# A change to a kernel

A Trainium2 kernel in raw Bass. Each change is traced through the code before it is run; then its result is given, and at the end why.

## The inputs

From the reference program:

~~~python
D_MODEL = 1024
BATCH = 1
SEQ = 512
DEPTH = 1
CHUNK = 64
Q_BLOCK = 128
NORM_EPS = 1e-6
MASK_VALUE = -1e30
TINY = 1e-30
MIX_WIDTH = D_MODEL
HGRN_HEADS = 4
HGRN_WIDTH = MIX_WIDTH // 4
HGRN_KEY_DIM = HGRN_WIDTH // HGRN_HEADS
HGRN_VAL_DIM = HGRN_WIDTH // HGRN_HEADS
POOL_WINDOWS = (2, 4, 8, 16)
POOL_GROUPS = len(POOL_WINDOWS)
POOL_WIDTH = MIX_WIDTH // 4
POOL_GROUP_DIM = POOL_WIDTH // POOL_GROUPS
FOX_HEADS = 8
FOX_WIDTH = MIX_WIDTH // 2
FOX_HEAD_DIM = FOX_WIDTH // FOX_HEADS
IN_WIDTHS = (HGRN_WIDTH, HGRN_WIDTH, HGRN_WIDTH, HGRN_WIDTH,
             POOL_WIDTH, POOL_WIDTH,
             FOX_WIDTH, FOX_WIDTH, FOX_WIDTH, FOX_WIDTH, FOX_HEADS)
IN_WIDTH = int(sum(IN_WIDTHS))
IN_SPLIT_POINTS = tuple(int(v) for v in np.cumsum(IN_WIDTHS)[:-1])
RWKV_HEAD = 64
RWKV_HEADS = D_MODEL // RWKV_HEAD
RWKV_DIM = RWKV_HEADS * RWKV_HEAD
DECAY_LORA = 64
ICLR_LORA = 64
GATE_LORA = 160
GN_EPS = 64e-5
RWKV_COLS = sum(RWKV_SPLIT)
NSA_HEAD = 64
CONV_W = 3
def setup_inputs(seed=0):
    out = dict(first_inputs(seed))
    for name, value in second_inputs(seed + 1).items():
        if name != "x":
            out[name + "_2"] = value
    return out
def setup_inputs(seed=0):
    import zlib
    import numpy as np
    out = dict(_drawn_inputs(seed))
    spreads = {}
    factors = {'rwkv_a0_2': 2.791, 'rwkv_ln_b_2': 4.801, 'cmp_pos_k_2': 8.0, 'ffn_conv_b_2': 4.124}
    for name, (base, spread) in spreads.items():
        noise = np.random.default_rng([zlib.crc32(name.encode()), seed]).standard_normal(out[name].shape)
        drawn = base * np.exp(spread * noise) if base else spread * noise
        out[name] = __import__('jax').numpy.asarray(drawn.astype(out[name].dtype))
    for name, factor in factors.items():
        out[name] = (out[name] * factor).astype(out[name].dtype)
    return out
~~~

## The kernel

This version passes the check below. Parts that the changes do not touch are left out, as marked.

~~~python
import concourse.bass as bass
from concourse import mybir
from contextlib import ExitStack
FP32 = mybir.dt.float32
FP32R = mybir.dt.float32r
ALU = mybir.AluOpType
ACT = mybir.ActivationFunctionType
AX = mybir.AxisListType
P = 128
T = 512
TT = T // P
D = 1024
# ... lines 13 to 28 left out
ARENA = 43200
PCOLS = {}
def _pack(names):
    at = 0
# ... lines 33 to 39 left out
RAW_AT = ARENA
# ... lines 41 to 45 left out
N_PCOLS = _pack([("pre_norm", KT), ("mix_pre", KT), ("ffn_pre", KT), ("hgrn_norm", 2), ("pool_scale", 2),
                 ("fox_bias", 1), ("mu_rkv", 24), ("mu_lora", 3), ("w0", KT), ("a0", KT), ("k_k", KT),
                 ("k_a", KT), ("r_k", KT), ("conv_w", 3 * 2 * FF_TILES), ("conv_b", 2 * FF_TILES)])
# ... lines 49 to 56 left out
def build_program(nc, d, x_saved, fc_saved, out):
    with ExitStack() as ctx:
        sems = {}
        def sem(name):
            if name not in sems:
                sems[name] = ctx.enter_context(nc.semaphore(name))
            return sems[name]
# ... lines 64 to 70 left out
        arena = nc.alloc_sbuf_tensor_at("arena", [P, ARENA], FP32, offset=start)
# ... lines 72 to 77 left out
        def view(at, *dims, of=arena):
            n = words(dims)
            v = of[:, at:at + n]
            if len(dims) == 2:
                v = v.rearrange("p (a b) -> p a b", a=dims[0])
            elif len(dims) == 3:
                v = v.rearrange("p (a b c) -> p a b c", a=dims[0], b=dims[1])
            elif len(dims) == 4:
                v = v.rearrange("p (a b c e) -> p a b c e", a=dims[0], b=dims[1], c=dims[2])
            return v
# ... lines 88 to 93 left out
        def params(name, k=0, parts=P):
            at = PCOLS[name][0] + k
            return par[0:parts, at:at + 1]
# ... lines 97 to 113 left out
        at = S0 + 4096
# ... lines 115 to 150 left out
        assert at <= ARENA, at
        oa_t = named("oa_t", S0, KT, T, dtype=FP32)
        norm_2 = view(S0 + 16384, TT, D)
        at = S0 + 4096
# ... lines 155 to 164 left out
        b_h, k_h = view(at + 2048, 2, T), view(at + 3072, 2, T)
        at += 4096
        v_tok, b_tok, k_tok = (view(at + 1024 * n, TT, 256) for n in range(3))
        at += 3072
        bonus, last_p, kk_stat = (view(at + 16 * n, 16) for n in range(3))
        at += 48
        gram, ba = view(at, TT, 4, 192), view(at + 3072, TT, 4, DH)
        pw_even, invt, e_late, inv = (view(at + 4096 + 1024 * n, TT, 4, DH) for n in range(4))
        mid = view(3072, TT, 4, DH)
        pw_odd, pwt = inv, mid
        m_all, s_all, s_part = (view(at + 4096 + 1024 * n, 2, 2, TT, DH) for n in (0, 2, 3))
        s_all = s_all.rearrange("p a b c v -> p (a b c v)").rearrange("p (m n v) -> p m n v", n=2, v=DH)
        br, ka, kr = (gram[:, :, :, n * DH:(n + 1) * DH] for n in range(3))
        r_q, k_q, v_q, lw_q, b_q, pm_q, pi_q, pp_q, av_q, kk_q, t1_q, t2_q = (
            view(1024 * n if n < 4 else at + 1024 * (n - 4), 2, T) for n in range(12))
        x_a, w_a = view(0, TT, 4, P), view(2048, TT, 4, P)
        e_m = [view(2048, TT, 4, DH), e_late]
# ... lines 182 to 193 stand in the diff
        ob_hi, ob_lo = named("ob_hi", at, KT, T), named("ob_lo", at + 4096, KT, T)
        at += 4096
        k_s, k_w = view(at, 2, T), view(at + 1024, 2, T)
        tab = view(at + 2048, 2, 2, T)
        v_both = view(at + 4096, 2, TT, 256)
        v_s, v_w = v_both[:, 0], v_both[:, 1]
        at += 6144
        xk, xv = view(at, 5, 8, 32), view(at + 2048, 5, 8, 32)
        nsa_prob = view(at, 8, T)
        at += 4096
        gates, gl_w = view(at, TT, 3, 16), named("gate_w", at + 192, KT, 48, dtype=FP32)
        gl_hi, gl_lo = named("gate_w_hi", at + 576, KT, 48), named("gate_w_lo", at + 192, KT, 48)
        at += 960
        w1k, w1v = view(at, 16, P), view(at + 2048, 16, P)
        nsa_pt = view(at, 8, T)
# ... lines 209 to 224 left out
        assert at <= ARENA, at
        nsa_o = view(0, KT, T)
        oa_hi, oa_lo = named("oa_hi", 0, KT, T), named("oa_lo", S0, KT, T)
        at = S0 + 12288
# ... lines 229 to 237 left out
        at = S0 + 2 * FF_TILES * T
# ... lines 239 to 300 left out
        J = {}
        def job(*key):
            J[key] = total[0]
            total[0] += 1
        def twice(q, *kinds):
            for kind in kinds:
                for n in range(2):
                    job(q, kind, n)
        for q in range(4):
            if q == 0:
                job(q, "k", 0)
            twice(q, "decay", "a")
            job(q, "k", 1)
            job(q, "r", 0)
            job(q, "ss")
# ... lines 316 to 323 stand in the diff
                for x in range(2):
                    job(q, "gram", c, x)
            twice(q, "tv")
            for lev, kinds in enumerate((("pa",), ("pa", "pd"), ("pa", "pd"))):
                for g in range(2):
                    for kind in kinds:
                        job(q, kind, g, lev)
                if lev == 0:
                    job(q, "bonus")
            for g in range(2):
                job(q, "pd", g, 3)
                job(q, "x0", g)
            for g in range(2):
                job(q, "mu", g, 0)
            twice(q, "ta")
            for g in range(2):
                job(q, "my", g, 0)
            for g in range(2):
# ... lines 342 to 347 stand in the diff
                for z in range(2):
                    job(q, "e", g, z)
            job(q, "g", 0)
            twice(q, "s")
            job(q, "g", 1)
            if q < 3:
                job(q + 1, "k", 0)
            twice(q, "y")
            job(q, "st")
        jobs("kcvc", 4)
        twice(3, "out")
        for n in range(8):
            job("q", n)
            for key in ((), ("hidden", 0), ("hidden", 1), ("blocks", 0), ("blocks", 1), ("gates", 0), ("gates", 1), ())[n:n + 1]:
                if key:
# ... lines 363 to 383 left out
        def ra(q, kind, n=0):
            return J[q, kind, n]
# ... lines 386 to 468 left out
        for q in range(4):
            for m, kind in ((1, "k"), (0, "r"), (2, "v")):
                channels(ra(q, kind), (0, cols(w2, 1024 * m + 256 * q, 1024 * m + 256 * q + 256)),
                         apart=ra(q, kind, 1) - ra(q, kind))
# ... lines 473 to 580 left out
        mu_rest = stat[:, 224:251]
# ... lines 582 to 591 left out
        def _(sp):
            for i in range(TT):
                sp.dma_start(x_tok[:, i, :], d["x"][i * P:(i + 1) * P, :]).then_inc(x_in[i], 16)
            def load(name, pairs):
                for dst, src in pairs:
                    sp.dma_start(dst, src).then_inc(sem("loaded_" + name), 16)
            for n, loads in enumerate(uses):
                if n == RAW_SLOTS:
                    load("start", L_START)
                    load("hg", L_HG)
                if n == use_of[J[0, "r", 0]]:
                    sp.wait_ge(sem("x_ready"), TT + 1)
                    load("rwkv", L_RW)
                    sp.dma_start(x_saved.rearrange("(i p) c -> p i c", p=P), x_tok).then_inc(x_out, 16)
                if n == use_of[J["q", 2]]:
# ... lines 607 to 613 stand in the diff
                    sp.dma_start(fc_saved.rearrange("o (h t) -> (o h) t", h=FOX_HEADS), fc_sum[0:8, :]).then_inc(
                        sem("fc_saved"), 16)
                    sp.wait_ge(sem("fc_saved"), 16)
                    load("fc_first", L_FIRST)
                if n == use_of[base["y1"] + TT - 1] + 1:
                    for i in range(TT):
                        wait_full(sp, base["p1", "v"] + i)
                    load("fc_last", L_LAST)
                if n >= RAW_SLOTS:
                    wait_released(sp, [p for p in range(len(pieces)) if pieces[p][0] == n - RAW_SLOTS][-1])
                for dst, src in loads:
                    sp.dma_start(dst, src).then_inc(w_loaded[n % RAW_SLOTS], 16)
            for i in range(TT):
                for hf in range(2) if i == TT - 1 else (None,):
                    part = slice(0, D) if hf is None else slice(512 * hf, 512 * hf + 512)
                    sp.wait_ge(sem("result_ready"), i + 1 + (hf or 0))
                    sp.dma_start(out[i * P:(i + 1) * P, part], x_tok[:, i, part]).then_inc(sem("result_out"), 16)
            sp.wait_ge(sem("result_out"), 16 * (TT + 1))
        @block.tensor
        def _(pe):
# ... lines 634 to 883 left out
            def rwkv_out(q):
                pe.wait_ge(sem("rwkv_o_ready"), q + 1)
                for n in range(2):
                    transposes(J[q, "out", n], [y_q[:, c, n * P:(n + 1) * P] for c in range(TT)])
# ... lines 888 to 899 left out
            for q in range(4):
                for kind, half in (("decay", slice(0, 64)), ("a", slice(64, 128))):
                    for n in range(2):
                        j = J[q, kind, n]
                        c0 = (2 * q + n) * P
                        claim(pe, j)
                        fill(j, mm(ps(j), lora_w[half, c0:c0 + P], lo_wa[half, :]))
                to_channels(J[q, "k", 1], h_both)
                to_channels(J[q, "r", 0], h_both)
                pe.wait_ge(sem("kk_squares"), 2 * (q + 1))
                by_head(J[q, "ss"], t1_q)
                to_channels(J[q, "r", 1], h_both)
                w_v = take_piece()
                claim(pe, J[q, "v", 0])
                some_channels(J[q, "v", 0], w_v, range(3))
                pe.wait_ge(sem("kk_scale"), q + 1)
# ... lines 916 to 923 stand in the diff
                    for n in range(2):
                        transposes(J[q, kind, n], [src[:, n, i * P:(i + 1) * P] for i in range(TT)])
                pe.wait_ge(sem("operands_ready"), 2 * (q + 1))
                for x in range(2):
                    claim(pe, J[q, "low", x])
                for c in range(TT):
                    for n in range(2):
                        at_ = (2 * c + n) * DH
                        for x in range(2):
                            for z in both:
                                tok = slice(c * P + z.start, c * P + z.stop)
                                ins = mm(ps(J[q, "low", x])[z, at_:at_ + DH], a_r[both[x], n, c, 0, z], b_h[both[x], n, tok])
                            if c == TT - 1 and n == 1:
                                fill(J[q, "low", x], ins)
                for c in range(TT):
                    for x in range(2):
                        claim(pe, J[q, "gram", c, x])
                    for n in range(2):
                        for m, src in enumerate((b_h, k_h)):
                            at_ = 192 * n + DH * m
                            for x in range(2):
                                j = J[q, "gram", c, x]
                                for z in both:
                                    tok = slice(c * P + z.start, c * P + z.stop)
                                    if m:
                                        ins = mm(ps(j)[z, at_:at_ + P], src[both[x], n, tok], a_r[both[x], n, c, :, z])
                                    else:
                                        ins = mm(ps(j)[z, at_:at_ + DH], src[both[x], n, tok], a_r[both[x], n, c, 1, z])
                                if n == 1 and m == 1:
                                    fill(j, ins)
                pe.wait_ge(sem("mixed"), 3 + 6 * (q + 1))
                for n in range(2):
                    transposes(J[q, "tv", n], [v_q[:, n, c * P:(c + 1) * P] for c in range(TT)])
# ... lines 957 to 962 stand in the diff
                    pe.wait_ge(sem("powers_turned"), 6 * q + g + 3)
                    pair_of_tiles(J[q, "pa", g, 1], g, pwt, pw_odd)
                    pe.wait_ge(sem("inv_started"), 2 * q + g + 1)
                    pair_of_tiles(J[q, "pd", g, 1], g, pw_odd, invt)
                for g in range(2):
                    wait_read(pe, J[q, "pa", g, 1])
                    pe.wait_ge(sem("powers_turned"), 6 * q + g + 5)
                    pair_of_tiles(J[q, "pa", g, 2], g, pwt, pw_even)
                    wait_read(pe, J[q, "pd", g, 1])
                    pair_of_tiles(J[q, "pd", g, 2], g, pw_even, invt)
                pe.wait_ge(sem("v_centred"), q + 1)
                for g in range(2):
                    wait_read(pe, J[q, "pa", g, 2])
                    wait_read(pe, J[q, "pd", g, 2])
                    pair_of_tiles(J[q, "pd", g, 3], g, pw_odd, invt)
# ... lines 978 to 981 left out
                for g in range(2):
                    wait_read(pe, J[q, "pd", g, 3])
                    pe.wait_ge(sem("between_ready"), 4 * q + g + 1)
                    pair_of_tiles(J[q, "mu", g, 0], g, e_m[0], invt)
                for n in range(2):
                    transposes(J[q, "ta", n], [a_r[:, n, c, 0, :] for c in range(TT)])
                for g in range(2):
                    pe.wait_ge(sem("inv_turned"), 4 * q + g + 1)
                    wait_read(pe, J[q, "mu", g, 0])
                    pair_of_tiles(J[q, "my", g, 0], g, inv, mid)
                for g in range(2):
                    wait_read(pe, J[q, "my", g, 0])
                    pe.wait_ge(sem("between_ready"), 4 * q + g + 3)
                    pair_of_tiles(J[q, "mu", g, 1], g, e_m[1], invt)
                for g in range(2):
# ... lines 997 to 1002 stand in the diff
                    if c % 2 == 0:
                        wait_read(pe, J[q, "my", c // 2, 1])
                        wait_read(pe, J[q, "x0", c // 2])
                    j = J[q, "w", c]
                    claim(pe, j)
                    for h in range(4):
                        for z in both:
                            ins = mm(ps(j)[z, h * P:(h + 1) * P], invt[z, c, h, :], x_a[z, c, h, :])
                    fill(j, ins)
                for kind in ("tb", "tk"):
                    for n in range(2):
                        wait_read(pe, J[q, kind, n])
                for g in range(2):
                    for z in range(2):
# ... lines 1017 to 1108 left out
            rwkv_out(3)
# ... lines 1110 to 1204 left out
        def _(act):
# ... lines 1206 to 1230 left out
            def stream_to(j, ahead=1):
                while next_piece[0] < min(piece_of[j] + 1 + ahead, len(pieces)):
                    stream_more()
            def hi_of(name, o, i):
                run(o, i, ACT.Copy).then_inc(sem(name + "_hi"), 1)
            def norm_hi(n, gain):
                for k in range(KT):
                    j = base["n%d" % (n + 1)] + k
                    wait_full(act, j)
                    run(h_hi[:, k, :], ps(j), ACT.Copy, scale=params(gain, k)).then_inc(sem("h_hi"), 1)
# ... lines 1241 to 1304 left out
            for name in P1:
                j = base["p1", name]
                stream_to(j)
                kind, n = name.rstrip("0123456789"), int(name[-1]) if name[-1].isdigit() else 0
# ... lines 1309 to 1314 left out
                elif kind == "f":
# ... lines 1316 to 1321 left out
                elif kind == "i":
                    for i in range(TT):
                        copy_out(j + i, hv_tok[:, i, :], width=256)
                elif kind == "u":
                    copy_out(j, u_b[:, n, :])
                elif kind == "qc":
                    copy_out(j, q_c[:, n, :], scale=-DH ** -0.5)
                elif kind == "kc":
                    copy_out(j, k_c[:, n, :])
                elif kind == "fc":
                    wait_full(act, j)
                    read(j, run(fc_x[0:8, :], ps(j)[96:104, :], ACT.Identity, bias=params("fox_bias")[96:104]))
# ... lines 1334 to 1366 left out
            def mix_high():
                act.wait_ge(sem("mix_ready"), 2)
                for k in range(4):
                    hi_of("mix", mix_hi[:, k, :], mix_t[:, k, :])
# ... lines 1371 to 1375 left out
            for k in range(4, KT):
                act.wait_ge(sem("mix_ready"), 1 + k // 2)
                hi_of("mix", mix_hi[:, k, :], mix_t[:, k, :])
# ... lines 1379 to 1392 left out
                    squares(name, n, 0, i, junk)
                load_roots()
                stream_to(base[name] + 4, 0)
                for i in range(TT + 1):
                    if i < TT:
                        post_root(name, n, i, junk)
                    if xn is not None and i:
                        if i == TT:
                            stream_more()
                        if i < TT:
                            act.wait_ge(sem("x_ready"), (TT + 1) * n + i)
                            x_root(n + 1, i - 1, xn)
                        else:
                            last_x_root(n + 1, xn)
            residual("y1", 0, 8192, norm_2)
# ... lines 1408 to 1419 stand in the diff
            act.wait_ge(sem("rest_ready"), 1)
            for n in range(3):
                to_mix(base["lora"] + n, mu_rest[:, 24 + n:25 + n])
            act.wait_ge(sem("mixed"), 3)
            run(lo_wa[0:64, :], lo_wa[0:64, :], ACT.Tanh)
            run(lo_g1, lo_g1, ACT.Sigmoid)
            run(lo_g2, lo_g2, ACT.Sigmoid).then_inc(sem("lora_ready"), 1)
            def to_heads(j, o, n=DH):
                wait_full(act, j)
                read(j, run(o, ps(j)[:, 0:512].rearrange("p (h x) -> p h x", x=n), ACT.Copy))
            def to_pair(j, g, o):
                copy_out(j, o[:, 2 * g:2 * g + 2].rearrange("p c h x -> p (c h x)"))
            def rwkv_out(q):
                for n in range(2):
                    copy_out(J[q, "out", n], oa_t[:, 2 * q + n, :])
            def y_out(q):
                o = y_q.rearrange("p c (n x v) -> p c n x v", n=2, x=2)
                halves_ = (slice(0, DH), slice(DH, P))
                for x in range(2):
                    j = J[q, "y", x]
                    wait_full(act, j)
                    src = ps(j).rearrange("p (c n v) -> p c n v", c=TT, n=2)
                    if x == 0:
                        ins = run(o[:, :, :, x, :], src, ACT.Copy)
                    else:
                        for z in range(2):
                            ins = run(o[halves_[z], :, :, x, :], src[halves_[1 - z]], ACT.Copy)
# ... lines 1447 to 1453 stand in the diff
            for q in range(4):
                for kind, dst, bias in (("decay", lw_q, "w0"), ("a", av_q, "a0")):
                    for n in range(2):
                        j = J[q, kind, n]
                        wait_full(act, j)
                        read(j, run(dst[:, n, :], ps(j), ACT.Sigmoid, bias=params(bias, 2 * q + n)))
                act.wait_ge(sem("mixed"), 3 + 6 * q + 1)
                run(t1_q[:, 0, :], k_q[:, 0, :], ACT.Square, scale=params("k_k", 2 * q)).then_inc(sem("kk_squares"), 1)
                mix_of(q, "k", 1)
                stream_to(J[q, "r", 0])
                act.wait_ge(sem("mixed"), 3 + 6 * q + 2)
                run(t1_q[:, 1, :], k_q[:, 1, :], ACT.Square, scale=params("k_k", 2 * q + 1)).then_inc(sem("kk_squares"), 1)
                act.wait_ge(sem("decay_sums"), q + 1)
                run(pi_q, b_q, ACT.Exp, bias=stat[:, 33:34], scale=-LOG_DECAY)
                run(pp_q, pp_q, ACT.Exp, bias=stat[:, 32:33], scale=LOG_DECAY)
                run(last_p, b_q.rearrange("p n (c t) -> p (n c) t", t=CHUNK)[:, :, CHUNK - 1], ACT.Exp, scale=LOG_DECAY)
                run(pm_q, b_q, ACT.Exp, bias=stat[:, 32:33], scale=LOG_DECAY).then_inc(sem("decays_ready"), 1)
                mix_of(q, "r", 0)
                stream_to(J[q, "r", 1])
                if q:
                    root("gn", q - 1, stat[:, 56:72], stat[:, 56:72])
                wait_read(act, J[q, "ss"])
# ... lines 1476 to 1484 stand in the diff
                for kind, dst in (("tb", b_tok), ("tk", k_tok), ("tv", v_tok)):
                    for n in range(2):
                        j = J[q, kind, n]
                        wait_full(act, j)
                        read(j, run(dst[:, :, n * P:(n + 1) * P],
                                    ps(j).rearrange("p (c x) -> p c x", c=TT), ACT.Copy))
                for lev in range(3):
                    for g in range(2):
                        if lev < 2:
                            act.wait_ge(sem("powers_turned"), 6 * q + 2 * lev + g + 3)
                        to_pair(J[q, "pa", g, lev], g, pw_even if lev == 1 else pw_odd)
                    if lev == 0:
                        stream_to(ra(q + 1, "k") if q < 3 else base["kcvc"])
                for g in range(2):
                    to_heads(J[q, "x0", g], x_a[:, 2 * g:2 * g + 2, :, 0:DH].rearrange("p c h v -> p (c h) v"))
                for g in range(2):
                    to_pair(J[q, "mu", g, 0], g, mid)
                for n in range(2):
                    j = J[q, "ta", n]
                    wait_full(act, j)
                    read(j, run(x_a[:, :, 2 * n:2 * n + 2, DH:P],
                                ps(j).rearrange("p (c x k) -> p c x k", c=TT, x=2), ACT.Copy))
# ... lines 1507 to 1512 stand in the diff
                    copy_out(J[q, "g", g], g_q[:, 2 * g:2 * g + 2, :].rearrange("p c x -> p (c x)"))
                y_out(q)
                if q < 3:
                    mix_of(q + 1, "k", 0)
                    stream_to(J[q + 1, "k", 1])
                for x in range(2):
                    wait_read(act, J[q, "y", x])
                run(sq_q, y_q, ACT.Square).then_inc(sem("gn_squared"), 1)
            act.wait_ge(sem("gates_ready"), 4)
            root("gn", 3, stat[:, 56:72], stat[:, 56:72])
            for m, dst in enumerate((xk, xv)):
                for n in range(2):
                    j = base["kcvc"] + 2 * m + n
                    stream_to(j)
# ... lines 1527 to 1533 left out
            rwkv_out(3)
# ... lines 1535 to 1651 left out
        def _(pool):
            pool_step = sem("pool_step")
# ... lines 1654 to 1671 left out
                    after(pool.tensor_tensor(a[up, 16:528], b[up, 16:528], b[up, 14:526], ALU.add))
                    after(pool.tensor_copy(b[up, 16:528], a[up, 16:528]))
                else:
                    after(pool.tensor_tensor(a[:, 16:528], b[:, 16:528], b[:, 14:526], ALU.add))
                    after(pool.tensor_tensor(b[:, 16:528], a[:, 16:528], a[:, 12:524], ALU.add))
                    after(pool.tensor_tensor(a[up, 16:528], b[up, 16:528], b[up, 8:520], ALU.add))
                    after(pool.tensor_copy(b[up, 16:528], a[up, 16:528]))
                after(pool.tensor_tensor(b[:, 16:528], b[:, 16:528], inv_count[:, c, :], ALU.mult))
                pool.tensor_tensor(b[:, 16:528], b[:, 16:528], u_b[:, c, :], ALU.subtract).then_inc(sem("pooled"), 1)
            pool.wait_ge(sem("rest_ready"), 1)
            pool.memset(g2_b[0:96, :], 0.0)
            have(pool, "rwkv")
            def scale_output(q):
                pool.wait_ge(sem("gates_ready"), q + 1)
                pool.wait_ge(sem("y_scaled"), q + 1)
# ... lines 1687 to 1694 stand in the diff
                    wait_read(pool, J[q, "low", x])
                for g in range(2):
                    pool.tensor_tensor(part(pw_even, g), part(low, g), over(m_blk, 8), ALU.mult).then_inc(
                        sem("powers_started"), 1)
                for g in range(2):
                    pool.wait_ge(sem("powers_turned"), 6 * q + g + 1)
                    pool.tensor_tensor(part(invt, g), part(ba, g), over(m_one, 8), ALU.add).then_inc(sem("inv_started"), 1)
                wait_full(pool, J[q, "tv", 1])
                for m in range(2):
                    if m:
                        wait_full(pool, J[q, "bonus"])
# ... lines 1706 to 1711 stand in the diff
                    wait_read(pool, J[q, "tv", n])
                wait_read(pool, J[q, "bonus"])
                v16, t16 = (x.rearrange("p c (h v) -> p (c h) v", v=DH) for x in (v_tok, t3_q))
                after(pool.tensor_tensor(t16, v16, along(bonus, DH), ALU.mult))
                after(pool.tensor_tensor(t3_q, t3_q, over(ln_q[:, 1, :], TT), ALU.add))
                after(pool.tensor_tensor(t3_q, t3_q, g_q, ALU.mult))
                pool.tensor_tensor(g_q, g_q, over(ln_q[:, 0, :], TT), ALU.mult).then_inc(sem("gates_ready"), 1)
            scale_output(3)
        @block.vector
        def _(dve):
            dve_step = sem("dve_step")
            steps = [0]
            def mark(ins):
                ins.then_inc(dve_step, 1)
                steps[0] += 1
# ... lines 1727 to 1735 left out
            def stt(o, a, s, b, op0, op1):
                return dve.scalar_tensor_tensor(o, a, s, b, op0, op1)
# ... lines 1738 to 1747 left out
            def stream_to(j, ahead=1):
                while next_piece[0] < min(piece_of[j] + 1 + ahead, len(pieces)):
                    stream_more()
# ... lines 1751 to 1760 left out
            def norm_lo(n, gain):
                for k in range(KT):
# ... lines 1763 to 1765 left out
                    read(j, stt(h_lo[:, k, :], ps(j), params(gain, k), h_hi[:, k, :].bitcast(FP32),
                                ALU.mult, ALU.subtract))
            def residual(name, n, y, gain, done, xn=None):
# ... lines 1769 to 1778 left out
                for i in range(TT + 1):
                    if i < TT:
# ... lines 1781 to 1786 left out
                        for part in (lo, hi) if i == TT - 1 else (slice(0, D),):
                            stt(x_tok[:, i, part], y[:, i, part], pick(post_scale, i), x_tok[:, i, part],
# ... lines 1789 to 1800 left out
                    w, j = (tile_of(s) + 1) * P, order["S", s, n]
# ... lines 1802 to 1880 left out
            def state_take(c):
# ... lines 1882 to 1889 left out
                else:
# ... lines 1891 to 1893 left out
                    for n in range(2):
                        ins = stt(hg_state[:, c, n, :], hg_state[:, c - 1, n, :], stat[:, 24 + 4 * n + c:25 + 4 * n + c],
                                  hg_new[:, n, :], ALU.mult, ALU.add)
                    ins.then_inc(sem("hg_states"), 1)
            for name in P1:
# ... lines 1899 to 1906 left out
                if name == "f0":
                    wait_read(dve, base["p1", "fc0"])
                    stt(a8, x8, -1.0, x8, ALU.mult, ALU.max).then_inc(sem("fox_abs"), 1)
                elif name == "q0":
                    for n in range(2):
                        wait_read(dve, base["p1", f"f{n}"])
                    stt(hg_log, f_a, -1.0, f_a, ALU.mult, ALU.max).then_inc(sem("hg_abs"), 1)
# ... lines 1914 to 1917 left out
                elif name == "ga0":
                    stream_more()
                    dve.wait_ge(sem("hg_logs"), 1)
                    then(stt(f_a, f_a, 0.0, hg_log, ALU.min, ALU.subtract))
# ... lines 1922 to 1931 left out
                elif name == "gb0":
                    dve.wait_ge(sem("fox_log"), 1)
                    then(stt(l8, x8, 0.0, e8, ALU.min, ALU.subtract))
# ... lines 1935 to 1968 left out
            def hg_mean():
# ... lines 1970 to 1972 left out
                for c in range(2):
                    j = fox["pool", c]
                    wait_full(dve, j)
                    read(j, stt(mix_t[:, 2 + c, :], ps(j), params("pool_scale", c), silu_gb[:, c, :], ALU.mult,
# ... lines 1977 to 1979 left out
            def hg_out():
                for n in range(2):
                    j = fox["spread", n]
                    wait_full(dve, j)
                    read(j, stt(hg_o[:, n, :], hg_o[:, n, :], params("hgrn_norm", n), ps(j), ALU.mult, ALU.mult))
# ... lines 1985 to 1988 left out
            def mix_low():
                for k in range(4):
                    lo_tile("mix", k, mix_lo, mix_t, mix_hi)
            def nothing():
                pass
            attend("fox", fox_bias, fox_factor, fox_finish, (hg_mean, nothing, hg_out, nothing, stream_more, mix_low))
            for k in range(4, KT):
                lo_tile("mix", k, mix_lo, mix_t, mix_hi)
            have(dve, "x1")
            have(dve, "y1")
            residual("y1", 0, y_tok1, gain1, sem("x_ready"), norm_2)
            norm_lo(1, "mix_pre")
            stream_more()
            dve.memset(stat[:, 32:33], MID)
            dve.memset(stat[:, 33:34], -MID)
            at_mu = PCOLS["mu_rkv"][0]
# ... lines 2005 to 2014 stand in the diff
                mix(base["lora"] + n, o, params("mu_lora", n))
            by_16 = lambda t: t.rearrange("p c (h v) -> p (c h) v", v=DH)
            ms, scale = stat[:, 56:72], stat[:, 72:88]
            def norm_sums(q):
                dve.wait_ge(sem("gn_squared"), q + 1)
                then(dve.reduce_sum(ms, by_16(sq_q), axis=AX.X))
                ts(ms, ms, 1.0 / DH, 64e-5, ALU.mult, ALU.add).then_inc(sem("gn_ms"), 1)
            def norm_scale(q):
                dve.wait_ge(sem("gn_root"), q + 1)
                then(dve.reciprocal(scale, ms))
                tt(by_16(y_q), by_16(y_q), along(scale, DH), ALU.mult).then_inc(sem("y_scaled"), 1)
            def mix_of(q, kind, n):
# ... lines 2027 to 2033 stand in the diff
                read(j, tt(o, o, ps(j), ALU.add))
            stream_to(ra(0, "k"))
            for q in range(4):
                next_k = ra(q + 1, "k") if q < 3 else base["kcvc"]
                mix_of(q, "k", 0)
                stream_to(J[q, "k", 1])
                for n in range(2):
                    wait_read(dve, J[q, "decay", n])
                if q == 0:
                    have(dve, "rwkv")
                for n in range(2):
                    m = mark(dve.tensor_tensor_scan(b_q[:, n, :], m_reset, lw_q[:, n, :], 0.0, ALU.mult, ALU.add))
                after(m)
                tt(pp_q, b_q, lw_q, ALU.subtract).then_inc(sem("decay_sums"), 1)
                for n in range(2):
                    wait_read(dve, J[q, "a", n])
                    ts(t2_q[:, n, :], av_q[:, n, :], 1.0, params("k_a", 2 * q + n), ALU.subtract, ALU.mult)
                mix_of(q, "k", 1)
# ... lines 2052 to 2054 left out
                mix_of(q, "r", 0)
                stream_to(J[q, "r", 1])
                j = J[q, "ss"]
                wait_full(dve, j)
                read(j, ts(kk_stat, ps(j)[:, 0:16], 1e-24, None, ALU.max))
                if q:
                    norm_scale(q - 1)
                dve.wait_ge(sem("kk_root"), q + 1)
                dve.reciprocal(kk_stat, kk_stat).then_inc(sem("kk_scale"), 1)
                mix_of(q, "r", 1)
                stream_to(J[q, "v", 0])
                for n in range(2):
                    j = J[q, "kk", n]
                    wait_full(dve, j)
                    read(j, stt(kk_q[:, n, :], k_q[:, n, :], params("k_k", 2 * q + n), ps(j), ALU.mult, ALU.mult))
                for n in range(2):
                    wait_read(dve, J[q, "kk", n])
# ... lines 2072 to 2079 stand in the diff
                for n in range(2):
                    stt(a_r[:, n, :, 0, :], by_tile(kk_q, n), -1.0, by_tile(pp_q, n), ALU.mult, ALU.mult)
                dve.wait_ge(sem("mixed"), 3 + 6 * q + 4)
# ... lines 2083 to 2098 stand in the diff
                    for x in range(2):
                        j = J[q, "gram", c, x]
                        wait_full(dve, j)
                        read(j, tt(gram[:, c, x:4:2, :], ps(j)[:, 0:384].rearrange("p (n s) -> p n s", n=2), over(m_gram, 2),
                                   ALU.mult))
                    if c >= 2:
                        g = c - 2
                        dve.wait_ge(sem("powers_started"), 2 * q + g + 1)
                        dve.transpose(flat(ba, g), flat(pw_even, g)).then_inc(sem("powers_turned"), 1)
                def turn_power(g, lev):
                    j = J[q, "pa", g, lev]
                    wait_full(dve, j)
                    dve.transpose(flat(pwt, g), ps(j)).then_inc(sem("powers_turned"), 1)
# ... lines 2112 to 2117 stand in the diff
                wait_full(dve, j)
                read(j, dve.tensor_copy(bonus, ps(j)[:, 0:16]))
                for n in range(2):
                    wait_read(dve, J[q, "tv", n])
                then(dve.reduce_sum(stat[:, 36:52], by_16(v_tok), axis=AX.X))
                then(ts(stat[:, 36:52], stat[:, 36:52], -1.0 / DH))
                for g in range(2):
                    turn_power(g, 1)
                    dve.wait_ge(sem("inv_started"), 2 * q + g + 1)
                    sum_into(J[q, "pd", g, 1], g, invt)
                tt(by_16(v_mid), by_16(v_tok), along(stat[:, 36:52], DH), ALU.add).then_inc(sem("v_centred"), 1)
# ... lines 2129 to 2135 stand in the diff
                    turn_inverse(J[q, "pd", g, 3], g)
                for g in range(2):
                    wait_read(dve, J[q, "pd", g, 3])
                    sum_into(J[q, "my", g, 0], g, invt)
                for g in range(2):
                    turn_inverse(J[q, "my", g, 0], g)
# ... lines 2142 to 2147 stand in the diff
                one = m_one.unsqueeze(1).unsqueeze(1).broadcast_to([P, 2, 2, DH])
                for g in range(2):
                    two = slice(2 * g, 2 * g + 2)
                    for z in range(2):
                        j = J[q, "e", g, z]
                        wait_full(dve, j)
                        o, e2 = a_r[:, :, two, 1, z * DH:(z + 1) * DH], ps(j).rearrange("p (m n c t) -> p m n c t", m=2, n=2, c=2)
                        tt(o, e2[:, 0], o, ALU.add)
                        read(j, tt(m_all[:, z, :, two, :], e2[:, 1], one, ALU.add))
                for z in range(2):
                    j = J[q, "s", z]
                    wait_full(dve, j)
                    read(j, tt(s_part[:, z].rearrange("p n c v -> p (n c) v"), ps(j).rearrange("p (m v) -> p m v", v=DH),
                               along(last_p[:, z:16:2], DH), ALU.mult))
                for z in range(2):
                    wait_read(dve, J[q, "s", z])
                st = J[q, "st"]
                for m in range(1, 7):
# ... lines 2166 to 2169 left out
                    for n in range(2):
                        ins = stt(s_all[:, m - 1, n, :], ps(st)[:, n * DH:(n + 1) * DH], last_p[:, 8 * n + m:8 * n + m + 1],
# ... lines 2172 to 2314 left out
            for n in range(11):
                for m in range(4):
# ... lines 2317 to 2326 left out
                    then(ts(o, z[:, 2:514], params("conv_w", cw + 2), params("conv_b", tile), ALU.mult, ALU.add))
                    then(stt(o, z[:, 1:513], params("conv_w", cw + 1), o, ALU.mult, ALU.add))
                    stt(o, z[:, 0:512], params("conv_w", cw), o, ALU.mult, ALU.add).then_inc(sem("conv_done"), 1)
# ... lines 2330 to 2383 left out
def _layouts(a):
# ... lines 2385 to 2387 left out
        at, n = PCOLS[name]
# ... lines 2389 to 2391 left out
    mu = a["rwkv_mu_2"][0]
# ... lines 2393 to 2398 left out
    put("mu_rkv", by_tile(mu[:3072]))
    at = PCOLS["mu_lora"][0]
    par[:, at:at + 2] = by_tile(mu[3072:3328])
    par[96:128, at + 2] = mu[3328:]
    for name in ("w0", "a0", "k_k", "k_a"):
        put(name, by_tile(a[f"rwkv_{name}_2"][0]))
    put("r_k", by_tile(a["rwkv_r_k_2"][0].reshape(-1)))
# ... lines 2406 to 2422 left out
def kernel(**inputs):
# ... lines 2424 to 2432 left out
    d = {name: nc.dram_tensor(f"in_{name}", v.shape, FP32, kind="ExternalInput").ap() for name, v in arrays.items()}
# ... lines 2434 to 2436 left out
    out = nc.dram_tensor("out_x", [T, D], FP32, kind="ExternalOutput").ap()
# ... lines 2438 to 2441 left out
~~~

## The check

Each version is built for the chip and then run in the instruction-level simulator with its race detector on. The run must end, and the outputs must be finite and agree with the reference within bounds. A version can fail by a data race, a semaphore race, a deadlock, NaN or inf, wrong values, a read of memory that it has not written, or a refusal by the build. The simulator fills memory that was never written with NaN and refuses most reads of bytes that still belong to an earlier tile. The race detector takes semaphore waits and drains, with what follows from them, as order. Queue order serves between TensorE's matmuls and transposes, except in the row-tile case below; on another engine it does not order a compute instruction's write after an earlier compute instruction's read, whatever the distance. It also counts as data races, when nothing orders them, two engines on one PSUM bank and 32-partition quadrant, reads included; two matmuls from different row tiles of one tiling mode into one bank and quadrant; and two Pool instructions in which different Q7 cores both read or both write the same 16 partitions, the cores being counted from each operand's start partition. A wait on an engine's compute instruction covers its earlier compute instructions. Most reads of SBUF or PSUM bytes last written under another tensor's name are refused, padding included.

## Change 1, to the kernel above

~~~diff
--- before.py
+++ after.py
@@ -182,12 +182,11 @@
         at += 8192
         z_pad, z_c = view(at, 2, 514), view(at + 1028, 2, T)
         ln_q = view(at + 2052, 2, 256)
-        assert at + 2564 <= ARENA
+        assert at + 4612 <= ARENA
         v_mid, y_q = (view(1024 * n, TT, 256, of=extra) for n in range(2))
         low = view(2048, TT, 4, DH, of=extra)
         v_by_head = v_mid.rearrange("p c (h v) -> p c h v", v=DH)
-        g_q, t3_q = (b_h.rearrange("p n t -> p (n t)"), k_h.rearrange("p n t -> p (n t)"))
-        g_q, t3_q = (x.rearrange("p (c x) -> p c x", c=TT) for x in (g_q, t3_q))
+        g_q, t3_q = (view(at + 2564 + 1024 * n, TT, 256) for n in range(2))
         sq_q = view(0, TT, 256)
         at = S0 + 4096
         q_n = view(at, KT, T)
@@ -316,8 +315,6 @@
             job(q, "r", 1)
             twice(q, "kk")
             job(q, "v", 0)
-            if q:
-                twice(q - 1, "out")
             job(q, "v", 1)
             twice(q, "tb", "tk", "low")
             for c in range(TT):
@@ -342,6 +339,8 @@
                 job(q, "mu", g, 1)
             for g in range(2):
                 job(q, "my", g, 1)
+            if q:
+                twice(q - 1, "out")
             for c in range(TT):
                 job(q, "w", c)
             for g in range(2):
@@ -607,7 +606,7 @@
                     for x in range(2):
                         wait_full(sp, J[3, "y", x])
                         wait_read(sp, J[3, "y", x])
-                    sp.wait_ge(sem("gates_ready"), 4)
+                    sp.wait_ge(sem("rwkv_o_ready"), 4)
                     load("nsa", L_NSA)
                 if n == use_of[base["p1", "gc2"]]:
                     sp.wait_ge(sem("fox_decay"), 1)
@@ -916,8 +915,6 @@
                 for n in range(2):
                     spread(J[q, "kk", n], kk_stat, n)
                 fill(J[q, "v", 0], some_channels(J[q, "v", 0], w_v, range(3, KT)))
-                if q:
-                    rwkv_out(q - 1)
                 to_channels(J[q, "v", 1], h_both)
                 pe.wait_ge(sem("operands_ready"), 2 * q + 1)
                 for kind, src in (("tb", b_h), ("tk", k_h)):
@@ -957,6 +954,7 @@
                 for g in range(2):
                     pe.wait_ge(sem("powers_turned"), 6 * q + g + 1)
                     pair_of_tiles(J[q, "pa", g, 0], g, ba, pw_even)
+                pe.wait_ge(sem("bonus_ready"), q + 1)
                 by_head(J[q, "bonus"], t1_q)
                 for g in range(2):
                     wait_read(pe, J[q, "pa", g, 0])
@@ -997,6 +995,8 @@
                     pe.wait_ge(sem("inv_turned"), 4 * q + g + 3)
                     wait_read(pe, J[q, "mu", g, 1])
                     pair_of_tiles(J[q, "my", g, 1], g, inv, mid)
+                if q:
+                    rwkv_out(q - 1)
                 for n in range(2):
                     wait_read(pe, J[q, "ta", n])
                 for c in range(TT):
@@ -1408,12 +1408,12 @@
             stream_more()
             norm_hi(1, "mix_pre")
             mixes = [0]
-            def to_mix(j, rest):
+            def to_mix(j, rest, ahead=1):
                 m = mixes[0]
                 mixes[0] += 1
                 if m >= 2:
                     act.wait_ge(sem("mixed"), m - 1)
-                stream_to(j)
+                stream_to(j, ahead)
                 wait_full(act, j)
                 run(z_pad[:, m % 2, 1:513], ps(j), ACT.Copy)
                 read(j, run(z_c[:, m % 2, :], ps(j), ACT.Copy, scale=rest))
@@ -1447,7 +1447,7 @@
                     read(j, ins)
             def mix_of(q, kind, n):
                 k = {"r": 0, "k": 8, "v": 16}[kind] + 2 * q + n
-                to_mix(J[q, kind, n], mu_rest[:, k:k + 1])
+                to_mix(J[q, kind, n], mu_rest[:, k:k + 1], ahead=0 if (kind, n) == ("v", 1) else 1)
             act.wait_ge(x_out, 16)
             mix_of(0, "k", 0)
             stream_to(J[0, "k", 1])
@@ -1476,9 +1476,6 @@
                 run(kk_stat, kk_stat, ACT.Sqrt).then_inc(sem("kk_root"), 1)
                 mix_of(q, "r", 1)
                 mix_of(q, "v", 0)
-                stream_to(J[q, "v", 1])
-                if q:
-                    rwkv_out(q - 1)
                 mix_of(q, "v", 1)
                 if q:
                     act.wait_ge(sem("gates_ready"), q)
@@ -1507,6 +1504,8 @@
                 phase_loads(act, "ln", L_LN[q])
                 for g in range(2):
                     to_pair(J[q, "mu", g, 1], g, mid)
+                if q:
+                    rwkv_out(q - 1)
                 for c in range(3):
                     copy_out(J[q, "w", c], w_a[:, c].rearrange("p h x -> p (h x)"))
                 for g in range(2):
@@ -1687,8 +1686,6 @@
                 after(pool.tensor_tensor(y_q, y_q, g_q, ALU.mult))
                 pool.tensor_tensor(y_q, y_q, t3_q, ALU.add).then_inc(sem("rwkv_o_ready"), 1)
             for q in range(4):
-                if q:
-                    scale_output(q - 1)
                 def part(t, g):
                     return t[:, 2 * g:2 * g + 2].rearrange("p c h x -> p (c h) x")
                 for x in range(2):
@@ -1706,6 +1703,8 @@
                     for g in range(2):
                         pool.tensor_tensor(part(e_m[m], g), part(low, g), over(m_e[:, m, :], 8), ALU.mult).then_inc(
                             sem("between_ready"), 1)
+                if q:
+                    scale_output(q - 1)
                 have(pool, "ln", q + 1)
                 for n in range(2):
                     wait_read(pool, J[q, "g", n])
@@ -2005,10 +2004,10 @@
             dve.memset(z_pad[:, :, 0:2], 0.0)
             ts(mu_rest, par[:, at_mu:at_mu + 27], -1.0, 1.0, ALU.mult, ALU.add).then_inc(sem("rest_ready"), 1)
             mixes = [0]
-            def mix(j, o, mu):
+            def mix(j, o, mu, ahead=1):
                 m = mixes[0]
                 mixes[0] += 1
-                stream_to(j)
+                stream_to(j, ahead)
                 wait_read(dve, j)
                 stt(o, z_pad[:, m % 2, 0:512], mu, z_c[:, m % 2, :], ALU.mult, ALU.add).then_inc(sem("mixed"), 1)
             for n, o in enumerate((lo_wa, lo_g1, lo_g2)):
@@ -2027,7 +2026,7 @@
                 o, k = {"r": (r_q, 0), "k": (k_q, 8), "v": (v_q, 16)}[kind]
                 if (q, kind, n) == (0, "k", 0):
                     dve.wait_ge(x_out, 16)
-                mix(J[q, kind, n], o[:, n, :], params("mu_rkv", k + 2 * q + n))
+                mix(J[q, kind, n], o[:, n, :], params("mu_rkv", k + 2 * q + n), 0 if (kind, n) == ("v", 1) else 1)
             def sum_into(j, g, t):
                 wait_full(dve, j)
                 o = t[:, 2 * g:2 * g + 2].rearrange("p c h x -> p (c h x)")
@@ -2072,8 +2071,6 @@
                 then(stt(k_q, t2_q, 1.0, k_q, ALU.add, ALU.mult))
                 then(tt(av_q, kk_q, av_q, ALU.mult))
                 dve.wait_ge(sem("decays_ready"), q + 1)
-                if q:
-                    dve.wait_ge(sem("rwkv_o_ready"), q)
                 tt(b_h, av_q, pi_q, ALU.mult)
                 tt(k_h, k_q, pi_q, ALU.mult).then_inc(sem("operands_ready"), 1)
                 by_tile = lambda t, n: t[:, n, :].rearrange("p (c t) -> p c t", c=TT)
@@ -2083,16 +2080,13 @@
                 for n in range(2):
                     ins = tt(a_r[:, n, :, 1, :], by_tile(r_q, n), by_tile(pm_q, n), ALU.mult)
                 ins.then_inc(sem("operands_ready"), 1)
-                for n in range(2):
-                    stt(t1_q[:, n, :], r_q[:, n, :], params("r_k", 2 * q + n), k_q[:, n, :], ALU.mult, ALU.mult)
                 mix_of(q, "v", 0)
-                stream_to(J[q, "v", 1])
-                mix_of(q, "v", 1)
                 for x in range(2):
                     j = J[q, "low", x]
                     wait_full(dve, j)
                     read(j, tt(low[:, :, x:4:2, :], ps(j).rearrange("p (c n s) -> p c n s", c=TT, n=2),
                                m_low.unsqueeze(1).unsqueeze(1).broadcast_to([P, TT, 2, DH]), ALU.mult))
+                mix_of(q, "v", 1)
                 def flat(t, g):
                     return t[:, 2 * g:2 * g + 2].rearrange("p c h x -> p (c h x)")
                 for c in range(TT):
@@ -2112,6 +2106,9 @@
                 def turn_inverse(j, g):
                     wait_read(dve, j)
                     dve.transpose(flat(inv, g), flat(invt, g)).then_inc(sem("inv_turned"), 1)
+                for n in range(2):
+                    ins = stt(t1_q[:, n, :], r_q[:, n, :], params("r_k", 2 * q + n), k_q[:, n, :], ALU.mult, ALU.mult)
+                ins.then_inc(sem("bonus_ready"), 1)
                 for g in range(2):
                     turn_power(g, 0)
                 j = J[q, "bonus"]
@@ -2129,7 +2126,6 @@
                 for g in range(2):
                     wait_read(dve, J[q, "pd", g, 1])
                     sum_into(J[q, "pd", g, 2], g, invt)
-                stream_to(next_k)
                 for g in range(2):
                     wait_read(dve, J[q, "pd", g, 2])
                     sum_into(J[q, "pd", g, 3], g, invt)
@@ -2142,6 +2138,7 @@
                 for g in range(2):
                     wait_full(dve, J[q, "mu", g, 1])
                     sum_into(J[q, "my", g, 1], g, invt)
+                stream_to(next_k)
                 j = J[q, "w", 3]
                 wait_full(dve, j)
                 read(j, dve.tensor_copy(w_a[:, 3].rearrange("p h x -> p (h x)"), ps(j)))
~~~

### Trace

1. The diff in order.
   - Layout: `g_q`, `t3_q` leave `b_h`, `k_h` for words at+2564 to at+4611; the assertion grows by 2048 words.
   - Jobs: the "out" pair of q-1 moves from between `v0` and `v1` to between `my1` and `w`.
   - SP: the wait before `L_NSA` becomes `rwkv_o_ready` 4.
   - PE: `rwkv_out(q - 1)` moves likewise, and the bonus matmul waits on the new `bonus_ready`.
   - ACT: `v1` streams with `ahead=0`, one `stream_to` goes, and the out copies move behind `mu1`.
   - Pool: `scale_output(q - 1)` moves behind the `e_m` products.
   - DVE: the same `ahead`; the `rwkv_o_ready` wait goes; `t1_q` products move behind the grams; `mix_of(v,1)` moves behind `low`; `stream_to(next_k)` moves behind `my1`.

2. Layout. z_pad takes 1028 words, z_c 1024 and ln_q 512, so ln_q ends at at+2564. g_q is at+2564..3587 and t3_q is at+3588..4611, agreeing with the assertion. Counting from S0+4096 with X words hidden before `b_h`'s base, z_pad starts at S0+19504+X and g_q at S0+22068+X. S0 and X are left out, so the total cannot be formed.

3. Do later-phase writes land on g_q or t3_q while Pool still needs them for q=3? `k_s` starts at S0+8192, `xk` at S0+14336 and `xv` at S0+16384, ending at S0+17664. These lie below g_q. `w1v` ends at S0+23488 and could overlap for small X. Whether those weights belong to `L_NSA` is hidden, but that load now waits on `rwkv_o_ready` 4, whose increment follows Pool's last reads.

4. Can that SP wait close a cycle? SP stops at the use of `("q",2)`. The fourth increment needs `y_scaled` 4, hence gn root 3, which ACT takes before its kcvc jobs. The job order puts out 3 before q0. At kcvc+3 a lookahead of one piece reaches q0, not q2. Some lines between are left out; the printed ones show no cycle.

5. Job order and banks, under an eight-bank ring (the allocation itself is hidden). From mu(0,0)=0: mu0 0..1, ta 2..3, my0 4..5, mu1 6..7, my1 8..9, out 10..11, w 12..15. Job 10 reuses ta0 and 11 reuses ta1, which ACT reads before it waits for out. w0 reuses my(0,0), read by DVE earlier. PE's issue order is also my1, out, w, and ACT's is mu1, out, w0..2. The orders agree.

6. Early part of a trip: v0=0, v1=1, tb 2..3 (with v0 at 0), tk 4..5, low 6..7, grams from 8. Gram(0,0) reuses v0 and gram(0,1) reuses v1, both released by ACT. Does ACT's v1 copy depend on the delayed DVE mix? For q=1 its m is 14, so it waits `mixed` >= 13. Mixes 0..12 meet that, the last being r1. It does not need v1's or v0's mix, so ACT goes on to tb and tk. DVE waits `low`, reads it, then mixes v1. PE needs `mixed` 15 only for tv, after all gram matmuls. Gram reads on DVE come after mix v1. No cycle.

7. Weight pieces. PE takes one piece for v0 and another for v1. With v0 as piece p, `mix_of(v,0)` has ahead 1 and streams while next_piece < p+2, so p+1 is prepared before DVE waits for `low`. v1 with ahead 0 has the same limit, p+2. The next k0 and k1 are prepared by ACT after pa level 0 and by DVE after my1. PE needs k0 only after e, g and s, and DVE's call precedes its w3 read. PE has finished v0 and v1 long before, so their piece buffers can be released. Slot counts are hidden, but no printed demand precedes its supply.

8. `t1_q`. It is view n=10, G+6144, the same words as `e_late`. Does Pool overwrite it before the late product is used? Pool's m=1 pass has `wait_full(pool, J[q, "bonus"])`, and PE's bonus waits `bonus_ready` q+1, incremented once per trip on the second product. A wait on that instruction covers the first. The write over the ss operand follows DVE's `wait_full` of ss.

9. Are the inputs r_q (0..1023) and k_q (1024..2047) still intact after the grams? Their next writer is ACT into `x_a`, from x0. PE's x0 comes after `v_centred`, which DVE increments after the t1 products. Closed. Waiting for `mixed` 3+6q+4 and the `then` on k_q covers the DVE results.

10. The removed DVE wait also ordered Pool's gate work of q-1. `bonus` is rewritten by DVE at trip q while Pool read it in t16 at q-1. DVE passes `powers_started` 2q+1 first, and that Pool increment follows gates_ready; a wait on an engine's compute instruction covers its earlier compute instructions.

11. y_q now lives through the middle of trip q, at extra 1024..2047. `v_mid` is extra 0..1023 and `low` starts at extra 2048, so neither touches it. Pool scales it after `y_scaled` q; PE transposes after `rwkv_o_ready` q; ACT's next `y_out` follows its own wait for the out jobs. For q=3 the tail call stands outside the loop as before. oa_t at S0..S0+4095 lies below the rwkv buffers counted from S0+4096.

12. g_q at trip q: ACT's `copy_out` follows out(q-1), hence `rwkv_o_ready` q, hence Pool's reads. Pool then rewrites t3_q, and queue order alone would not order that write after its own earlier read. The chain is scale_output increment, PE transpose, ACT out copy, ACT g copy, then `wait_read(pool, J[q, "g", n])` on Pool. That supplies the order.

13. Could Pool's new position starve PE? Pool reaches `scale_output(q - 1)` after both e_m passes, needing only low, tv and bonus. PE issues all three before rwkv_out. `y_scaled` q is incremented before the kk work. At q=0 every moved call for q-1 is guarded, and the first out pair comes in trip 1.

14. No fault follows from the printed lines. The riskiest new access is Pool's rewrite of t3_q and g_q after the late scale, closed by `wait_read(pool, J[q, "g", n])` through ACT's out copies. The remaining exposure is the hidden arena total and the hidden staging code. The forecast is that the version meets the check.

Verdict before the run: it passes the check (chance of passing: 80 in 100).

### Result

The version passed the check. It also gave the right result on a Trainium2 chip.

## Why change 1 passed

A near version failed with a data race:

~~~text
RaceCondition: Single-core race (core 0)
READ(arena_49) without proper synchronization with prior op WRITE(arena_49) that updates loaded_nsa to 128, but this READ only waited on loaded_nsa >= 0. The prior op is SDMA packets on HWDGE queue of SP (qSPDynamicHW) engines 0,1,2,3,4,5,6,7,8,9,10,11,12,13,14,15 (#60 on engine 0).
Prior Instruction I-187 :  SP DMACopy out=[dt.float32@arena_49_set+38166:[[43200, 128], [1, 2048]]] in=[dt.float32@in_c_cmp_bias_set:[[2048, 128], [1, 2048]]] queue=qSPDynamicHW mode=Copy oob_is_err=True cce_op=AluOpType.bypass single_packet=False ant_dge_precooked=True  update:S[loaded_nsa]+=16
[cut]
~~~

From that version to this one:

~~~diff
--- before.py
+++ after.py
@@ -607,5 +607,5 @@
                         wait_full(sp, J[3, "y", x])
                         wait_read(sp, J[3, "y", x])
-                    sp.wait_ge(sem("gates_ready"), 4)
+                    sp.wait_ge(sem("rwkv_o_ready"), 4)
                     load("nsa", L_NSA)
                 if n == use_of[base["p1", "gc2"]]:
~~~

The easiest place to break was the reuse of arena space after the last block. `g_q` and `t3_q` left `b_h` and `k_h` for `view(at + 2564 + 1024 * n, TT, 256)`. Pool still reads them in `scale_output(3)`: `after(pool.tensor_tensor(y_q, y_q, g_q, ALU.mult))`, then the add of `t3_q` that increments `rwkv_o_ready`. `gates_ready` reaches 4 one stage earlier, when `g_q` is written, so it says nothing about those reads. `sp.wait_ge(sem("rwkv_o_ready"), 4)` before `load("nsa", L_NSA)` does: the increment sits on Pool's last read.

The near version keeps `gates_ready` 4 there and differs in nothing else. Its message names the SP DMA from `in_c_cmp_bias` into arena words 38166 to 40213, the update that takes `loaded_nsa` to 128, against a READ with no wait on it. The reader is not named; likely it is Pool's read of `g_q` or `t3_q`. The rule comes from the message and the stated check: only waits and drains, with what follows from them, order the reads with the load, and here SP's wait on the increment on Pool's last read does. In the kernel before the change, the old place in `b_h` and `k_h` likely lay outside these loads, so `gates_ready` 4 sufficed; the load addresses are left out.

The trace in hindsight. The forecast was right. Step 3 decided it: it asks whether later loads reach `g_q` or `t3_q` and closes on `rwkv_o_ready` 4, which the near run confirms. Step 14 ranks another access, the rewrite of `t3_q` and `g_q`, as riskiest; the near failure lies at the SP load.

Step 13 is false in "needing only low, tv and bonus": Pool also waits on `powers_turned` 6q+1 and 6q+2 before building `invt`. DVE supplies both in the gram loop at c = 2 and 3, so nothing blocks.

Steps 2 and 3 rested on left-out layout and load lists, 4 and 7 on left-out staging, 5 and 6 on an assumed ring of eight banks. The pass settles the arena total, the staging and the absence of a deadlock.

To carry over. When a buffer moves to a new address, check the later DMA loads that cover that address, and that the semaphore they wait on is incremented after the buffer's last read rather than after its last write.
